# A change to a kernel

A Trainium2 kernel in raw Bass. Each change is traced through the code before it is run; then its result is given, and at the end why.

## The inputs

From the reference program:

~~~python
D_MODEL = 1024
BATCH = 1
SEQ = 128
DEPTH = 1
DEC_BATCH = 1
DEC_SEQ = 512
PAST_LEN = 128
GRID_W = 64
N_FOURIER_GROUPS = 4
FOURIER_GROUP_DIM = 128
D_FOURIER = N_FOURIER_GROUPS * FOURIER_GROUP_DIM
RWKV_HEAD_DIM = 64
D_RWKV = D_MODEL
N_RWKV_HEADS = D_RWKV // RWKV_HEAD_DIM
LORA_W = 64
LORA_A = 64
LORA_G = 128
N_DIR = 2
SHORT_CONV = 3
GN_EPS = 64e-5
N_EXPERTS = 16
CAPACITY_FACTOR = 2
D_EXPERT = 2048
LN_EPS = 1e-5
DEEPNORM_ALPHA = (2.0 * DEPTH) ** 0.25
DEEPNORM_BETA = (8.0 * DEPTH) ** -0.25
IN_WIDTHS = (D_FOURIER, 3 * D_RWKV, N_DIR * LORA_W, N_DIR * LORA_A, LORA_G, D_MODEL, D_MODEL)
D_IN = sum(IN_WIDTHS)
SPLIT_POINTS = tuple(sum(IN_WIDTHS[:i + 1]) for i in range(len(IN_WIDTHS) - 1))
kernel_name = "fnet_rwkv7_ec_moe_diffusion_step"
_drawn_inputs = setup_inputs
def setup_inputs(seed: int = 0) -> dict:
    key = jax.random.key(seed)
    ks = iter(jax.random.split(key, 40))
    nrm = lambda shape, s: jax.random.normal(next(ks), shape, jnp.float32) * s
    D, R, H, N, E, L = D_MODEL, D_RWKV, N_RWKV_HEADS, RWKV_HEAD_DIM, N_EXPERTS, DEPTH
    conv_center = jnp.zeros((SHORT_CONV, 1), jnp.float32).at[SHORT_CONV // 2].set(1.0)
    return {
        "x_prompt": nrm((BATCH, SEQ, D), 1.0),
        "x_sample": nrm((DEC_BATCH, DEC_SEQ, D), 1.0),
        "state_fwd": nrm((DEC_BATCH, L, H, N, N), 0.5),
        "state_bwd": nrm((DEC_BATCH, L, H, N, N), 0.5),
        "c": nrm((DEC_BATCH, D), 1.0),
        "c_ctx": nrm((D,), 1.0),
        "w_ada": nrm((L, D, 6 * D), 0.5 * D ** -0.5),
        "b_ada": nrm((L, 6 * D), 0.02),
        "w_in": nrm((L, D, D_IN), D ** -0.5),
        "conv_w": conv_center + nrm((L, SHORT_CONV, 3 * R), 0.2),
        "w_decay0": jax.random.uniform(next(ks), (L, N_DIR, R), jnp.float32, -6.0, -1.0),
        "w_decay_up": nrm((L, N_DIR, LORA_W, R), 0.1 * LORA_W ** -0.5),
        "a0": nrm((L, N_DIR, R), 0.1),
        "a_up": nrm((L, N_DIR, LORA_A, R), 0.1 * LORA_A ** -0.5),
        "g_up": nrm((L, LORA_G, R), LORA_G ** -0.5),
        "k_k": 0.85 + nrm((L, R), 0.05),
        "k_a": 1.0 + nrm((L, R), 0.05),
        "r_k": nrm((L, H, N), 0.1),
        "gn_g": 1.0 + nrm((L, R), 0.05),
        "gn_b": nrm((L, R), 0.02),
        "w_fo": nrm((L, D_FOURIER, D), D_FOURIER ** -0.5),
        "w_ro": nrm((L, R, D), R ** -0.5),
        "w_out": nrm((L, D, D), DEEPNORM_BETA * D ** -0.5),
        "ln1_g": 1.0 + nrm((L, D), 0.05),
        "ln1_b": nrm((L, D), 0.02),
        "w_router": nrm((L, D, E), D ** -0.5),
        "w_e1": nrm((L, E, D, D_EXPERT), D ** -0.5),
        "w_e3": nrm((L, E, D, D_EXPERT), D ** -0.5),
        "w_e2": nrm((L, E, D_EXPERT, D), DEEPNORM_BETA * D_EXPERT ** -0.5),
        "ln2_g": 1.0 + nrm((L, D), 0.05),
        "ln2_b": nrm((L, D), 0.02),
    }
def setup_inputs(seed=0):
    import zlib
    import numpy as np
    out = dict(_drawn_inputs(seed))
    spreads = {}
    factors = {'state_fwd': 8.0,
     'state_bwd': 8.0,
     'w_decay_up': 7.616,
     'gn_g': 27.6,
     'gn_b': 64.0,
     'ln1_b': 2.833,
     'ln2_b': 2.772}
    for name, (base, spread) in spreads.items():
        noise = np.random.default_rng([zlib.crc32(name.encode()), seed]).standard_normal(out[name].shape)
        drawn = base * np.exp(spread * noise) if base else spread * noise
        out[name] = __import__('jax').numpy.asarray(drawn.astype(out[name].dtype))
    for name, factor in factors.items():
        out[name] = (out[name] * factor).astype(out[name].dtype)
    return out
~~~

## The kernel

This version passes the check below. Parts that the changes do not touch are left out, as marked.

~~~python
from contextlib import ExitStack
import numpy as np
import concourse.bass as bass
from concourse import mybir
F32, F32R, BF16 = mybir.dt.float32, mybir.dt.float32r, mybir.dt.bfloat16
ALU = mybir.AluOpType
ACT = mybir.ActivationFunctionType
P = 128
DM = 1024
KD = DM // P
LAT, CTX = 512, 128
TOK = LAT + CTX
NT = TOK // P
CT = NT - 1
HD = 64
# ... lines 16 to 18 left out
NE = 16
DE = 2048
CAP_L, CAP_C = 2 * LAT // NE, 2 * CTX // NE
CAP = CAP_L + CAP_C
FQ = 4
FW = DE // FQ
LEVELS = 7
DECAY = float(np.exp(-0.5))
ALPHA = float(2.0 ** 0.25)
# ... lines 28 to 57 left out
    c["iota_slot"] = np.tile(np.arange(1, CAP + 1, dtype=np.float32), (P, 1))
# ... lines 59 to 61 left out
def front_phase(nc, d, ident, x, hT, lora):
    CW, CP, NR = 256, 4, 6
    RW = CP * CW
    NL = 3 * P
    with ExitStack() as ctx:
        sb = lambda n, s: ctx.enter_context(nc.sbuf_tensor(n, s, F32))
        sem = lambda n: ctx.enter_context(nc.semaphore(n))
# ... lines 69 to 71 left out
        bias, mod = sb("b_ada_sb", [P, NR, CW]), sb("mod_sb", [P, NR, CW])
# ... lines 73 to 78 left out
        wide = [ctx.enter_context(nc.psum_tensor(f"ps_in{j}", [P, 1024], F32)) for j in range(4)]
# ... lines 80 to 83 left out
        s_mtr, s_mt, s_out = sem("s_modT_tr"), sem("s_modT"), sem("s_mod_out")
        s_w, s_dft = sem("s_w_first"), sem("s_dft")
        s_tr, s_ht = sem("s_x_tr"), [sem("s_hT_dve"), sem("s_hT_act")]
# ... lines 87 to 168 left out
            def turn_x(k):
                if k >= 3:
                    pe.wait_ge(s_ht[(k - 3) % 2], (k - 3) // 2 + 1)
                for t in range(NT):
                    if k == 0:
                        pe.wait_ge(s_x[t], 16)
                    last = pe.transpose(wide[k % 3][:, t * P:(t + 1) * P], x[:, t, k * P:(k + 1) * P], ident[:, :])
                last.then_inc(s_tr, 1)
# ... lines 177 to 257 left out
def scan_phase(nc, d, ident, hT, lora, spare):
    NG, NPROB = NT, 4
    ORDER = [0, 3, 1, 2, 4]
    POS = {g: n for n, g in enumerate(ORDER)}
    GROUPS, CHUNKS, BANKS = ((0, 2), (2, 4), (4, 5)), (slice(0, 4, 3), slice(1, 3, 1), slice(4, 5, 1)), ((0, 1), (2, 3), (4, 5))
# ... lines 263 to 267 left out
    HALVES = (slice(0, HD), slice(HD, P))
# ... lines 269 to 275 left out
    with ExitStack() as ctx:
        sb = lambda n, s, dt=F32: ctx.enter_context(nc.sbuf_tensor(n, s, dt))
        sem = lambda n: ctx.enter_context(nc.semaphore(n))
# ... lines 279 to 287 left out
        sg = [sb(f"sg{n}", [P, TOK]) for n in range(2)]
        rate = [sb(f"rate{n}", [P, TOK]) for n in range(2)]
        G, e1, e2 = sb("G_T", [P, TOK]), sb("e1_T", [P, TOK]), sb("e2_T", [P, TOK])
        AR = [[sb(f"AR{m}{n}", [P, NT, 2, P]) for n in range(2)] for m in range(2)]
        K = [sb(f"K{n}", [P, TOK]) for n in range(2)]
        B = [sb(f"B{n}", [P, TOK]) for n in range(2)]
# ... lines 294 to 298 left out
        TT, M = [spare[:, n * NG * NPROB * P:(n + 1) * NG * NPROB * P].rearrange("p (g q n) -> p g q n", g=NG, q=NPROB)
# ... lines 300 to 304 left out
        S = [[sb(f"S{m}{n}", [P, P]) for n in range(2)] for m in range(2)]
# ... lines 306 to 320 left out
        s_turn, s_kk, s_pe_turn = sem("s_turn"), sem("s_kk"), sem("s_pe_turn")
# ... lines 322 to 334 left out
        s_mu, s_yc, s_ysq, s_g, s_gs, s_var, s_vare, s_std, s_yg, s_ygo = (
            sem("s_mean_mm"), sem("s_y_centred"), sem("s_y_sq"), sem("s_g_mm"), sem("s_g_sb"), sem("s_var_mm"),
            sem("s_var_eps"), sem("s_std"), sem("s_yg"), sem("s_yg_out"))
        block = ctx.enter_context(nc.Block())
        rows = [("conv_w", 0, 0, 72), ("w_decay0", 1, 0, 16), ("a0", 1, 16, 16), ("k_k", 1, 32, 8), ("k_a", 1, 40, 8),
                ("r_k", 1, 48, 8), ("gn_g", 1, 56, 8), ("gn_b", 1, 64, 8)]
# ... lines 341 to 581 left out
        def _(pe):
# ... lines 583 to 710 left out
            def part(i, m, n, kind):
                at, k = i * 2 * NT + 2 * CHAIN.index(n), CHAIN.index(n) - 1
                for dr in range(2):
# ... lines 714 to 716 left out
                    if kind == "X":
                        if c != CT:
                            pe.wait_ge(s_sp, i * 2 * CT + 2 * n + dr + 1)
                        for h in range(2):
                            cs = slice(h * HD, (h + 1) * HD)
                            last = pe.matmul(X[:, cs], NRR[:, p0 + h, 0, :], Vt[m][:, c, cs], start=(c == CT or h == 0), stop=(c == CT),
                                             skip_group_check=True)
# ... lines 724 to 726 left out
                    if kind == "U":
                        pe.wait_ge(s_xs, at + dr + 1)
                        for h in range(2):
                            cs = slice(h * HD, (h + 1) * HD)
# ... lines 731 to 736 left out
            def output(m, c):
                Y = F[0][:, c * P:(c + 1) * P]
                for dr in range(2):
                    for h in range(2):
                        p, cs = NPROB * POS[c] + 2 * dr + h, slice(h * HD, (h + 1) * HD)
                        pe.matmul(Y[cs, :], U(dr, c)[:, cs], NRR[:, p, 2, :], start=(dr == 0), stop=False, skip_group_check=True)
                        last = pe.matmul(Y[cs, :], Vt[m][:, c, cs], NRR[:, p, 1, :], start=False, stop=(c == CT and dr == 1),
                                         skip_group_check=True)
                if c != CT:
                    for dr in range(2):
                        last = pe.matmul(Y, Sp(dr, c), AR[m][dr][:, c, 1, :], start=False, stop=(dr == 1), skip_group_check=True)
                return last
            def body(i, m, first, last):
# ... lines 750 to 789 left out
                for dr in range(2):
                    last_ = pe.transpose(bank(5)[:, dr * P:(dr + 1) * P], Sctx[dr][:, :], ident[:, :])
# ... lines 792 to 799 left out
        def _(v):
# ... lines 801 to 839 left out
            def operands(i, m, dr, which):
                for n in which:
                    e = (e1, e2)[(3 * dr + n) % 2]
                    v.wait_ge(s_e, 6 * i + 3 * dr + n + 1)
                    if n == 0:
                        ins = v.tensor_tensor(AR[m][dr][:, :, 1, :], chunks(r), chunks(e), ALU.mult)
                    elif n == 1:
                        ins = v.scalar_tensor_tensor(AR[m][dr][:, :, 0, :], chunks(kk), -1.0, chunks(e), ALU.mult, ALU.mult)
                    else:
                        v.tensor_tensor(K[dr][:, :], K[dr][:, :], e[:, :], ALU.mult)
                        ins = v.tensor_tensor(B[dr][:, :], rate[dr][:, :], e[:, :], ALU.mult)
# ... lines 851 to 853 left out
            def front(n, i, m):
                if n in (J_R, J_K, J_V):
# ... lines 856 to 865 left out
                    for c0, c1 in wide:
                        ins = v.scalar_tensor_tensor(dst[:, c0:c1 - 1], ps[:, c0 + 1:c1], cur[m][:, C_CONV2 + n:C_CONV2 + n + 1],
# ... lines 868 to 914 left out
            def masks(i, n):
                g = ORDER[n]
                for dr in range(2):
                    for h in range(2):
                        p = NPROB * n + 2 * dr + h
                        src = b_pair(p)
# ... lines 921 to 926 left out
            def state(i, m, n):
                for dr in range(2):
# ... lines 929 to 931 left out
                    for h in range(2):
                        hs = slice(h * HD, (h + 1) * HD)
                        src, e = b_chain(dr, c)[hs, 2 * P + h * HD:2 * P + (h + 1) * HD], eT[m][hs, dr, 0, c:c + 1]
                        if c == CT:
                            ins = v.tensor_scalar(Sctx[dr][hs, hs], src, e, None, ALU.mult)
# ... lines 937 to 943 left out
            def body(i, m, first, last):
# ... lines 945 to 950 left out
                for rd in range(TOP):
                    for b in range(NGR):
# ... lines 953 to 955 left out
                        if rd < TOP - 1:
                            v.wait_ge(s_dtt, i * NS + n + 1)
                            if rd < TOP - 2:
                                v.tensor_tensor(wide_of(TD, b), wide_of(TD, b), ps_of(b_z(b), b), ALU.add).then_inc(s_tt, 1)
                            else:
                                for hs in HALVES:
                                    ins = v.tensor_tensor(TT[hs, CHUNKS[b], :, hs], wide_of(TD, b)[hs], ps_of(b_z(b), b)[hs], ALU.add)
                                ins.then_inc(s_tt, 1)
                            v.wait_ge(s_dt, i * ND + n + 1)
                            v.tensor_tensor(wide_of(T, b), wide_of(T, b), ps_of(b_dt(b), b), ALU.add).then_inc(s_t, 1)
# ... lines 966 to 972 left out
def merge_phase(nc, d, ident, hT, x1, h2, affT, posT):
    G1, SH2, SC2 = 2 * DM, 3 * DM, 4 * DM
    with ExitStack() as ctx:
        sb = lambda n, s: ctx.enter_context(nc.sbuf_tensor(n, s, F32))
        sem = lambda n: ctx.enter_context(nc.semaphore(n))
# ... lines 978 to 994 left out
        s_w, s_wo, s_vec, s_x = [sem("s_w_merge0"), sem("s_w_merge1")], sem("s_w_out"), sem("s_vec"), sem("s_x_again")
# ... lines 996 to 1006 left out
        def _(sp):
            def load(i, j):
                for n, (src, col) in enumerate(w_src):
                    sp.dma_start(w[j][n][:, :, :], src[:, :, bass.ds(col + (2 * i + j) * P, P)]).then_inc(s_w[j], 16)
# ... lines 1011 to 1016 left out
            for t in range(NT):
                src = d["x_sample"][0, t * P:(t + 1) * P, :] if t < CT else d["x_prompt"][0]
                sp.dma_start(x1[:, t, :], src).then_inc(s_x, 16)
            for j in range(2):
                for dst, col in ((g1b, G1), (sc2, SC2), (sh2, SH2)):
                    sp.dma_start(dst[j][:, :], d["mod"][j:j + 1, col:col + DM].to_broadcast([P, DM])).then_inc(s_vec, 16)
            sp.dma_start(lng[:, :], d["ln1_g"].to_broadcast([P, DM])).then_inc(s_vec, 16)
            sp.dma_start(lnb[:, :], d["ln1_b"].to_broadcast([P, DM])).then_inc(s_vec, 16)
# ... lines 1025 to 1028 left out
            for t in range(NT):
                sp.wait_ge(s_h2, t + 1)
                sp.dma_start(d["x1"][t * P:(t + 1) * P, :], x1[:, t, :]).then_inc(s_x1, 16)
                sp.dma_start(d["h2"][t * P:(t + 1) * P, :], h2[:, t, :]).then_inc(s_x1, 16)
            sp.wait_ge(s_x1, 2 * 16 * NT)
        @block.scalar
        def _(act):
            with act.Fori(0, KD // 2) as i:
                for j in range(2):
                    act.wait_ge(s_mt, 2 * i + j + 1)
                    for n in range(2):
                        act.wait_ge(s_mm, 8 * i + 4 * j + n + 1)
                        act.activation(gate[n][:, :], F[n][:, 0:TOK], ACT.Sigmoid).then_inc(s_gate, 1)
# ... lines 1042 to 1044 left out
            for t in range(NT):
# ... lines 1046 to 1048 left out
                act.activation(h2T[t % 2][:, :, :], F[t % 2][:, :].rearrange("p (k n) -> p k n", k=KD), ACT.Copy).then_inc(s_h2s, 1)
# ... lines 1050 to 1054 left out
        def _(pe):
            with pe.Fori(0, KD // 2) as i:
                for j in range(2):
                    pe.wait_ge(s_w[j], 64 * i + 64)
# ... lines 1059 to 1097 left out
        def _(v):
            v.sem_inc(s_mt, 1)
            with v.Fori(0, KD // 2) as i:
                for j in range(2):
# ... lines 1102 to 1106 left out
                    v.tensor_tensor(mT[:, bass.ds(2 * i + j, 1), :].rearrange("p a n -> p (a n)"), gate[0][:, :], gate[1][:, :],
                                    ALU.add).then_inc(s_mt, 1)
            v.wait_ge(s_vec, 16 * 8)
            v.wait_ge(s_x, 16 * NT)
            for j in range(2):
                v.tensor_scalar(sc2[j][:, :], sc2[j][:, :], 1.0, None, ALU.add)
            for t in range(NT):
                j = t // CT
                y = h2[:, t, :]
# ... lines 1116 to 1118 left out
                v.scalar_tensor_tensor(x1[:, t, :], x1[:, t, :], ALPHA, y, ALU.mult, ALU.add)
# ... lines 1120 to 1125 left out
                v.tensor_scalar(mv[:, 2:3], mv[:, 1:2], LN_EPS, None, ALU.add).then_inc(s_st, 1)
# ... lines 1127 to 1129 left out
                v.tensor_scalar(x1[:, t, :], x1[:, t, :], mv[:, 0:1], mv[:, 3:4], ALU.subtract, ALU.mult)
# ... lines 1131 to 1133 left out
                v.tensor_tensor(x1[:, t, :], x1[:, t, :], lnb[:, :], ALU.add)
# ... lines 1135 to 1137 left out
                v.tensor_tensor(y, y, sh2[j][:, :], ALU.add).then_inc(s_h2, 1)
            for t in range(NT):
                if t == 0:
                    v.wait_ge(s_lg, NT)
                v.tensor_reduce(sm[:, 2:3], F[2][:, t * NE:(t + 1) * NE], mybir.AxisListType.X, ALU.max)
                v.drain()
                v.tensor_scalar(sm[:, 0:1], sm[:, 2:3], -1.0, None, ALU.mult).then_inc(s_mx, 1)
                v.wait_ge(s_ex, t + 1)
                v.reciprocal(sm[:, 3:4], sm[:, 1:2])
                v.drain()
                v.tensor_scalar(affT[:, t, 0:NE], affT[:, t, 0:NE], sm[:, 3:4], None, ALU.mult)
            v.drain().then_inc(s_af, 1)
            v.wait_ge(s_at, 1)
            v.memset(ones[:, :], 1.0)
            v.tensor_copy(work[:, :], F[3][0:NE, 0:TOK])
            v.drain()
            for c0, c1, cap in ((0, LAT, CAP_L), (LAT, TOK, CAP_C)):
                for _ in range(cap // 8):
                    v.max(top8[:, :], work[:, c0:c1])
                    v.drain()
                    v.match_replace(work[:, c0:c1], top8[:, :], work[:, c0:c1], -1.0)
                    v.drain()
            v.tensor_scalar(mask[:, :], work[:, :], 0.0, None, ALU.is_lt)
            v.drain()
            for c0, c1 in ((0, LAT), (LAT, TOK)):
                v.tensor_tensor_scan(pos[:, c0:c1], ones[:, c0:c1], mask[:, c0:c1], float(CAP_L if c0 else 0), ALU.mult, ALU.add)
            v.drain()
            v.tensor_tensor(pos[:, :], pos[:, :], mask[:, :], ALU.mult).then_inc(s_pos, 1)
            v.wait_ge(s_pt, 1)
# ... lines 1167 to 1245 stand in the diff
            sp.wait_ge(s_ln2, 32)
            for j in range(2):
# ... lines 1248 to 1304 stand in the diff
                if not last:
# ... lines 1306 to 1314 stand in the diff
        def _(pe):
            def slots(n):
                pe.wait_ge(s_sel, n + 1)
# ... lines 1318 to 1325 stand in the diff
                if h == 0:
                    pe.wait_ge(s_xg[j], 16 * n + 16)
                if m == 0:
                    pe.wait_ge(s_ids, n + 1)
                else:
                    pe.wait_ge(s_xt, 4 * n + m)
# ... lines 1332 to 1460 stand in the diff
    with ExitStack() as ctx:
        sb = lambda n, s, dt=F32: ctx.enter_context(nc.sbuf_tensor(n, s, dt))
        sem = lambda n: ctx.enter_context(nc.semaphore(n))
        x = sb("x_summed", [P, NT, DM])
        stats, mv = sb("ln2_stats", [P, NT, 2, 6]), sb("ln2_mv", [P, NT, 4])
        s_x = [sem(f"s_x_summed{t}") for t in range(NT)]
        s_st, s_sd, s_rs, s_sc = sem("s_ln2_var"), sem("s_ln2_std"), sem("s_ln2_root"), sem("s_ln2_scaled")
        s_fin, s_out = [sem(f"s_final{t}") for t in range(NT)], sem("s_final_out")
        block = ctx.enter_context(nc.Block())
        @block.sync
        def _(sp):
            for t in range(NT):
                sp.dma_start(x[:, t, :], d["x1"][t * P:(t + 1) * P, :]).then_inc(s_x[t], 16)
            for t in (0, 2, 1, 4, 3):
                sp.wait_ge(s_fin[t], 1)
                dst = d["y_sample"][0, t * P:(t + 1) * P, :] if t < CT else d["y_prompt"][0]
                sp.dma_start(dst, x[:, t, :]).then_inc(s_out, 16)
            sp.wait_ge(s_out, 16 * NT)
        @block.scalar
        def _(act):
            for t in range(NT):
                act.wait_ge(s_st, t + 1)
                act.activation(mv[:, t, 2:3], mv[:, t, 2:3], ACT.Sqrt).then_inc(s_sd, 1)
                if t in ASIDE:
                    act.wait_ge(s_rs, t + 1)
                    act.activation(x[:, t, :], x[:, t, :], ACT.Copy, scale=mv[:, t, 3:4]).then_inc(s_sc, 1)
        @block.gpsimd
        def _(g_):
            for n, t in enumerate(ASIDE):
                g_.wait_ge(s_sc, n + 1)
                g_.tensor_tensor(x[:, t, :], x[:, t, :], lnb[:, :], ALU.add).then_inc(s_fin[t], 1)
        @block.vector
        def _(v):
            for t in range(NT):
# ... lines 1495 to 1500 left out
                v.tensor_scalar(mv[:, t, 2:3], mv[:, t, 1:2], EPS, None, ALU.add).then_inc(s_st, 1)
                v.scalar_tensor_tensor(x[:, t, :], x[:, t, :], mv[:, t, 0:1], lng[:, :], ALU.subtract, ALU.mult)
# ... lines 1503 to 1505 left out
                if t not in ASIDE:
                    v.scalar_tensor_tensor(x[:, t, :], x[:, t, :], mv[:, t, 3:4], lnb[:, :], ALU.mult, ALU.add).then_inc(s_fin[t], 1)
def layer(nc, d):
    sb = lambda ctx, n, s: ctx.enter_context(nc.sbuf_tensor(n, s, F32))
    with ExitStack() as whole:
        ident = sb(whole, "ident_sb", [P, P])
        h_both = sb(whole, "h_both", [P, KD * TOK])
        hT = h_both[:, :].rearrange("p (k t) -> p k t", k=KD)
        h2 = h_both[:, :].rearrange("p (t n) -> p t n", t=NT)
        affT, posT = sb(whole, "affT", [P, NT, NE]), sb(whole, "posT", [P, NT, NE])
        with ExitStack() as mixer:
            x1 = sb(mixer, "x1", [P, NT, DM])
            with ExitStack() as lo:
                lora = [sb(lo, f"lora{n}", [P, TOK]) for n in range(3)]
                first = nc.free_semaphores[0]
                front_phase(nc, d, ident, x1, hT, lora)
                nc.sync.sem_clear(range(first, nc.free_semaphores[0]))
                scan_phase(nc, d, ident, hT, lora, x1[:, :, :].rearrange("p t n -> p (t n)"))
            merge_phase(nc, d, ident, hT, x1, h2, affT, posT)
        with ExitStack() as late:
            ln2 = [sb(late, f"x_gathered{j}", [P, DM]) for j in range(2)]
# ... lines 1527 to 1533 left out
def kernel(**inputs):
# ... lines 1535 to 1542 left out
    for name, shape in OUTPUTS:
        d[name] = nc.dram_tensor(f"out_{name}", shape, F32, kind="ExternalOutput").ap()
    d["mod"] = nc.dram_tensor("mod_scratch", (2, 6 * DM), F32).ap()
# ... lines 1546 to 1548 left out
    d["h2"] = nc.dram_tensor("h2_scratch", (TOK, DM), F32).ap()
# ... lines 1550 to 1552 left out
~~~

## The check

Each version is built for the chip and then run in the instruction-level simulator with its race detector on. The run must end, and the outputs must be finite and agree with the reference within bounds. A version can fail by a data race, a semaphore race, a deadlock, NaN or inf, wrong values, a read of memory that it has not written, or a refusal by the build. The simulator fills memory that was never written with NaN and refuses most reads of bytes that still belong to an earlier tile.

## Change 1, to the kernel above

~~~diff
--- before.py
+++ after.py
@@ -1167,79 +1167,90 @@
             v.tensor_copy(posT[:, :, 0:NE], F[2][:, 512:512 + NT * NE].rearrange("p (t e) -> p t e", t=NT))
 def expert_phase(nc, d, ident, affT, posT, spare):
     G2 = 5 * DM
-    NST, FK, NR = 2 * FQ, FW // P, NE // 2
+    NR, HF, KQ = NE // 2, 2, 4
+    FH, FK = DE // HF, DE // HF // P
+    NBUF, STEP, ROUND = 8, 6, 24
     W1, W3, W2 = range(3)
+    A, B = slice(0, CAP_L), slice(CAP_L, CAP)
+    GRP = [slice(32 * g, 32 * g + CAP_C) for g in range(4)]
+    UP, DOWN = slice(HD, P), slice(0, HD)
     with ExitStack() as ctx:
         sb = lambda n, s, dt=F32: ctx.enter_context(nc.sbuf_tensor(n, s, dt))
         sem = lambda n: ctx.enter_context(nc.semaphore(n))
-        pair = lambda n, s: [sb(f"{n}_{x}", s, F32R) for x in ("hi", "lo")]
-        shape = [[P, KD, FW], [P, KD, FW], [P, FK, DM]]
-        with ExitStack() as landing:
-            raw = [[landing.enter_context(nc.sbuf_tensor(f"w{n}_raw{j}", sh, F32)) for j in range(2)] for n, sh in zip((1, 3, 2), shape)]
-        low_of = [[sb(f"w{n}_lo{j}", sh, F32R) for j in range(2)] for n, sh in zip((1, 3, 2), shape)]
-        high_of = [sb(f"w{n}_hi", sh, F32R) for n, sh in zip((1, 3, 2), shape)]
+        raw = [sb(f"w_piece{b}", [P, KQ, DM]) for b in range(NBUF)]
         iota, tokid = sb("iota_slot_sb", [P, CAP]), sb("tok_id_sb", [P, NT])
         cur, colv = sb("slot_cur", [P, NT, 2]), sb("gate_tok", [P, NT, 2, 2])
         sel_l, sel_c = sb("sel_lat", [P, CT, 2, CAP_L]), sb("sel_ctx", [P, 2, CAP_C])
-        xT = [pair(f"xT{j}", [P, KD, CAP]) for j in range(2)]
+        xT = [sb(f"xT{j}", [P, KD, CAP]) for j in range(2)]
         slot_tok = [sb(f"slot_tok{j}", [CAP, 1], mybir.dt.uint32) for j in range(2)]
+        row = [sb(f"row_out{j}", [CAP, 1], mybir.dt.uint32) for j in range(2)]
         xg = [t[0:CAP, :] for t in spare]
-        gt = [sb(f"gate_slot{j}", [CAP, 2]) for j in range(2)]
-        gN = sb("gate_slot_next", [CAP, 2])
-        hs = [sb(f"hidden{j}", [CAP, FW]) for j in range(2)]
-        hT = pair("hiddenT", [P, FK, CAP])
-        ye = [sb(f"ye{j}", [CAP, DM + 2]) for j in range(2)]
+        gt, gN = [[sb(f"{n}{j}", [CAP, 2]) for j in range(2)] for n in ("gate_slot", "gate_slot_next")]
         g2row = sb("gate2_slot", [CAP, DM])
-        row = [sb(f"row_out{j}", [CAP, 1], mybir.dt.uint32) for j in range(2)]
-        psH = [ctx.enter_context(nc.psum_tensor(f"ps_h{j}", [P, 1024], F32)) for j in range(2)]
-        psY = ctx.enter_context(nc.psum_tensor("ps_y", [P, 1024], F32))
-        psT = ctx.enter_context(nc.psum_tensor("ps_t", [P, 512], F32))
+        sg, sgB = sb("sigmoid_lat", [P, FH]), sb("sigmoid_ctx", [P, 512])
+        hid, hidB = sb("hidden_lat", [CAP_L, FH]), sb("hidden_ctx", [HD, 512])
+        hT = sb("hiddenT", [P, FK, CAP])
+        ye = [sb(f"ye{j}", [CAP, DM]) for j in range(2)]
+        psA = ctx.enter_context(nc.psum_tensor("ps_h_lat", [P, FH], F32))
+        psB = ctx.enter_context(nc.psum_tensor("ps_h_ctx", [P, 512], F32))
+        psT = ctx.enter_context(nc.psum_tensor("ps_t", [P, 1024], F32))
+        psY = ctx.enter_context(nc.psum_tensor("ps_y_lat", [P, 512], F32))
+        psYB = ctx.enter_context(nc.psum_tensor("ps_y_ctx", [P, 512], F32))
         psG = ctx.enter_context(nc.psum_tensor("ps_gather", [P, 512], F32))
-        s_raw = [[sem(f"s_w{n}_landed{j}") for j in range(2)] for n in (1, 3, 2)]
-        s_hi, s_lo = [[sem(f"s_w{n}_{x}") for n in (1, 3, 2)] for x in ("hi", "split")]
-        s_used = [sem("s_w1_used"), sem("s_w3_used"), sem("s_w2_used")]
+        s_raw, s_used = [sem(f"s_piece{b}") for b in range(NBUF)], sem("s_pieces_used")
         s_cst, s_turn, s_fetch, s_g2 = sem("s_moe_const"), sem("s_load_turn"), sem("s_fetch_turn"), sem("s_gate2")
         s_sel, s_id, s_ids, s_xtr, s_xt = sem("s_sel"), sem("s_slot_mm"), sem("s_slot_tok"), sem("s_x_turned"), sem("s_xT")
         s_xg = [sem("s_x_gathered0"), sem("s_x_gathered1")]
-        s_sg, s_hh, s_tr, s_hth, s_ht, s_ye = (sem("s_sigmoid"), sem("s_hidden"), sem("s_hidden_tr"),
-                                               sem("s_hiddenT_hi"), sem("s_hiddenT"), sem("s_ye"))
+        s_sg, s_hh, s_tr, s_ht = sem("s_sigmoid"), sem("s_hidden"), sem("s_hidden_tr"), sem("s_hiddenT")
+        s_yc, s_ye, s_pe_turn = sem("s_y_copied"), sem("s_ye"), sem("s_pe_turn2")
         s_out, s_ln2 = [sem("s_ye_out0"), sem("s_ye_out1")], sem("s_ln2_vec")
         block = ctx.enter_context(nc.Block())
         views = [d["w_e1"][0].rearrange("e (k p) f -> p e k f", p=P), d["w_e3"][0].rearrange("e (k p) f -> p e k f", p=P),
                  d["w_e2"][0].rearrange("e (f p) n -> p e f n", p=P)]
         KH = KD // 2
+        at_zero = lambda i: isinstance(i, int) and i == 0
+        tfv = psT[:, :].rearrange("p (b n) -> p b n", b=2)[:, :, 0:FK // 2 * CAP].rearrange("p b (f c) -> p b f c", c=CAP)
         def rounds(eng, body):
             body(0, True, False)
             with eng.Fori(1, NR - 1) as i:
                 body(i, False, False)
             body(NR - 1, False, True)
+        def landed(eng, i, p):
+            b = p % NBUF
+            eng.wait_ge(s_raw[b], 16 * (3 * i + p // NBUF + 1 - (b in (4, 5))))
+        def consumed(eng, i, p):
+            early = isinstance(i, int) and ROUND * i + p < 4
+            eng.wait_ge(s_used, ROUND * i + p + (1 if early else -1))
         @block.sync
         def _(sp):
-            sp.dma_start(iota[:, :], d["iota_slot"]).then_inc(s_cst, 16)
-            sp.dma_start(tokid[:, :], d["tok_id"]).then_inc(s_cst, 16)
-            for j, (r0, r1) in enumerate(((0, CAP_L), (CAP_L, CAP))):
-                sp.dma_start(g2row[r0:r1, :], d["mod"][j:j + 1, G2:G2 + DM].to_broadcast([r1 - r0, DM])).then_inc(s_g2, 16)
-            def load(w, i, s):
-                e = bass.ds(2 * i + s // FQ, 1)
-                q = s % FQ
-                src = views[w][:, e, :, q * FW:(q + 1) * FW] if w != W2 else views[w][:, e, q * FK:(q + 1) * FK, :]
-                sp.dma_start(raw[w][s % 2][:, :, :], src.rearrange("p a k f -> p (a k) f")).then_inc(s_raw[w][s % 2], 16)
+            def load(i, p):
+                s, n = divmod(p, STEP)
+                if n < 4:
+                    e, hf, w = 2 * i + s // 2, s % 2, (W1, W3)[n % 2]
+                    src = views[w][:, bass.ds(e, 1), n // 2 * KQ:(n // 2 + 1) * KQ, hf * FH:(hf + 1) * FH]
+                else:
+                    e, hf = (2 * i - 1, 1) if s == 0 else (2 * i + (s - 1) // 2, (s - 1) % 2)
+                    f0 = hf * FK + (n - 4) * KQ
+                    src = views[W2][:, bass.ds(e, 1), f0:f0 + KQ, :]
+                sp.dma_start(raw[p % NBUF][:, :, :], src.rearrange("p a k f -> p (a k) f")).then_inc(s_raw[p % NBUF], 16)
+            def consts():
+                sp.dma_start(iota[:, :], d["iota_slot"]).then_inc(s_cst, 16)
+                sp.dma_start(tokid[:, :], d["tok_id"]).then_inc(s_cst, 16)
+                for j, rows in enumerate((A, B)):
+                    sp.dma_start(g2row[rows, :], d["mod"][j:j + 1, G2:G2 + DM].to_broadcast([rows.stop - rows.start, DM])).then_inc(s_g2, 16)
             def body(i, first, last):
-                for s in range(NST):
-                    if not (last and s >= NST - 2):
-                        for w in (W1, W3):
-                            sp.wait_ge(s_used[w], NST * i + s + 1)
-                            load(w, i + (s + 2) // NST, (s + 2) % NST)
-                    if not (first and s == 0) and not (last and s == NST - 1):
-                        sp.wait_ge(s_used[W2], NST * i + s)
+                for p in range(ROUND):
+                    if first and p in (4, 5):
+                        continue
+                    if not first or p >= NBUF:
+                        consumed(sp, i, p - NBUF)
                         sp.sem_inc(s_turn, 1)
-                        load(W2, i + (s + 1) // NST, (s + 1) % NST)
-            for s in range(2):
-                load(W1, 0, s)
-                load(W3, 0, s)
-            for s in range(2):
-                load(W2, 0, s)
+                    load(i, p)
+            consts()
             rounds(sp, body)
+            for p in (4, 5):
+                consumed(sp, NR, p - NBUF)
+                load(NR, p)
             sp.wait_ge(s_xt, 4 * NR)
             for t, name in zip(spare, ("ln2_g", "ln2_b")):
                 sp.dma_start(t[:, :], d[name].to_broadcast([P, DM])).then_inc(s_ln2, 16)
@@ -1248,57 +1259,53 @@
                 sp.wait_ge(s_out[j], 16 * NR)
         @block.scalar
         def _(act):
-            def high(w, i, s):
-                act.wait_ge(s_raw[w][s % 2], 16 * (NST // 2 * i + s // 2) + 16)
-                if not (isinstance(i, int) and NST * i + s == 0):
-                    act.wait_ge(s_used[w], NST * i + s)
-                act.activation(high_of[w][:, :, :], raw[w][s % 2][:, :, :], ACT.Copy).then_inc(s_hi[w], 1)
-            def gated(i, j):
-                act.wait_ge(s_used[W2], NST * i + (j + 1) * FQ)
-                if not (isinstance(i, int) and i == 0):
+            def turned_h(i, s):
+                act.wait_ge(s_tr, 4 * i + s + 1)
+                act.activation(hT[:, :, :].rearrange("p (b f) c -> p b f c", b=2), tfv, ACT.Copy).then_inc(s_ht, 1)
+            def sigmoid(i, s):
+                consumed(act, i, STEP * s + 3)
+                act.activation(sg[UP, :], psA[UP, :], ACT.Sigmoid)
+                for g in (2, 3):
+                    ins = act.activation(sgB[GRP[g], :], psB[GRP[g], :], ACT.Sigmoid)
+                ins.then_inc(s_sg, 1)
+            def copied(i, j):
+                consumed(act, i, (2 * j + 3) * STEP - 1)
+                if not at_zero(i):
                     act.wait_ge(s_out[j], 16 * i)
-                act.activation(ye[j][:, DM:DM + 2], gt[j][:, :], ACT.Copy)
-                act.activation(ye[j][:, 0:DM], psY[0:CAP, :], ACT.Copy, scale=gt[j][:, 0:1]).then_inc(s_ye, 1)
+                act.activation(ye[j][A, 0:512], psY[DOWN, :], ACT.Copy)
+                act.activation(ye[j][A, 512:DM], psY[UP, :], ACT.Copy)
+                for g in range(4):
+                    ins = act.activation(ye[j][B, g * 256:(g + 1) * 256], psYB[GRP[g], 0:256], ACT.Copy)
+                ins.then_inc(s_yc, 1)
             def body(i, first, last):
-                for s in range(NST):
-                    more = not (last and s == NST - 1)
-                    if more:
-                        high(W1, i, s + 1)
-                    act.wait_ge(s_used[W3], NST * i + s + 1)
-                    act.wait_ge(s_tr, NST * i + s + 1)
-                    act.activation(hs[s % 2][:, :], psH[s % 2][0:CAP, 0:FW], ACT.Sigmoid).then_inc(s_sg, 1)
-                    if more:
-                        high(W3, i, s + 1)
+                for s in range(4):
+                    if s:
+                        turned_h(i, s - 1)
+                    elif not first:
+                        turned_h(i - 1, 3)
+                    sigmoid(i, s)
                     if s == 0 and not first:
-                        gated(i - 1, 1)
-                    if s == FQ:
-                        gated(i, 0)
-                    high(W2, i, s)
-                    act.wait_ge(s_tr, NST * i + s + 3)
-                    act.activation(hT[0][:, :, :], psT[:, 0:FK * CAP].rearrange("p (f c) -> p f c", c=CAP), ACT.Copy).then_inc(s_hth, 1)
-            high(W1, 0, 0)
-            high(W3, 0, 0)
+                        copied(i - 1, 1)
+                    if s == 2:
+                        copied(i, 0)
             rounds(act, body)
-            gated(NR - 1, 1)
+            turned_h(NR - 1, 3)
+            copied(NR - 1, 1)
         @block.gpsimd
         def _(g_):
             def fetch(n):
                 g_.wait_ge(s_ids, n + 1)
                 g_.sem_inc(s_fetch, 1)
                 for j in range(2):
-                    g_.indirect_dma_start(out=xg[j][:, :], out_offset=None, in_=d["h2"],
+                    g_.indirect_dma_start(out=xg[j], out_offset=None, in_=d["h2"],
                                           in_offset=bass.IndirectOffsetOnAxis(ap=slot_tok[j][:, 0:1], axis=0)).then_inc(s_xg[j], 16)
             def add_rows(i, j):
-                g_.wait_ge(s_ye, 2 * i + j + 2)
-                g_.sem_inc(s_fetch, 1)
-                g_.tensor_copy(row[j][:, :], ye[j][:, DM + 1:DM + 2])
-                g_.tensor_tensor(ye[j][:, 0:DM], ye[j][:, 0:DM], g2row[:, :], ALU.mult)
-                g_.drain()
-                if j == 1 or not (isinstance(i, int) and i == 0):
+                g_.wait_ge(s_ye, 2 * i + j + 1)
+                if j == 1 or not at_zero(i):
                     g_.wait_ge(s_out[1 - j], 16 * i + 16 * j)
                 g_.sem_inc(s_fetch, 1)
                 g_.indirect_dma_start(out=d["x1"], out_offset=bass.IndirectOffsetOnAxis(ap=row[j][:, 0:1], axis=0),
-                                      in_=ye[j][:, 0:DM], in_offset=None, compute_op=ALU.add).then_inc(s_out[j], 16)
+                                      in_=ye[j][:, :], in_offset=None, compute_op=ALU.add).then_inc(s_out[j], 16)
             def body(i, first, last):
                 if not first:
                     add_rows(i - 1, 1)
@@ -1306,9 +1313,6 @@
                     fetch(i + 1)
                 add_rows(i, 0)
             fetch(0)
-            g_.wait_ge(s_g2, 32)
-            g_.tensor_scalar(g2row[:, :], g2row[:, :], 1.0 / ALPHA, None, ALU.mult)
-            g_.drain()
             rounds(g_, body)
             add_rows(NR - 1, 1)
         @block.tensor
@@ -1318,8 +1322,8 @@
                 for j in range(2):
                     o = KH * CAP + 2 * j
                     for t in range(CT):
-                        pe.matmul(psG[0:CAP_L, o:o + 2], sel_l[:, t, j, :], colv[:, t, j, :], start=(t == 0), stop=(t == CT - 1))
-                    last = pe.matmul(psG[CAP_L:CAP, o:o + 2], sel_c[:, j, :], colv[:, CT, j, :], start=True, stop=True)
+                        pe.matmul(psG[A, o:o + 2], sel_l[:, t, j, :], colv[:, t, j, :], start=(t == 0), stop=(t == CT - 1))
+                    last = pe.matmul(psG[B, o:o + 2], sel_c[:, j, :], colv[:, CT, j, :], start=True, stop=True)
                 last.then_inc(s_id, 1)
             def turn_x(n, m):
                 j, h = m // 2, m % 2
@@ -1332,129 +1336,152 @@
                 for k in range(KH):
                     last = pe.transpose(psG[:, k * CAP:(k + 1) * CAP], xg[j][:, (h * KH + k) * P:(h * KH + k + 1) * P], ident[0:CAP, 0:CAP])
                 last.then_inc(s_xtr, 1)
-            def split_product(out, x, w, k, ks, first, last_):
-                pe.matmul(out, x[0][:, k, :], w[0][:, k, ks], start=first, stop=False, skip_group_check=True)
-                pe.matmul(out, x[0][:, k, :], w[1][:, k, ks], start=False, stop=False, skip_group_check=True)
-                return pe.matmul(out, x[1][:, k, :], w[0][:, k, ks], start=False, stop=last_, skip_group_check=True)
-            def hidden(w, i, s):
-                pe.wait_ge(s_lo[w], NST * i + s + 1)
-                if w == W1:
-                    pe.wait_ge(s_hh, NST * i + s + 1)
-                    if s == 0:
-                        pe.wait_ge(s_xt, 4 * i + 2)
-                    if s == FQ:
-                        pe.wait_ge(s_xt, 4 * i + 4)
-                out = psH[s % 2][0:CAP, 0:FW] if w == W1 else psH[s % 2][0:CAP, FW:2 * FW]
-                for k in range(KD):
-                    last = split_product(out, xT[s // FQ], (high_of[w], low_of[w][s % 2][:, :, :]), k, slice(0, FW), k == 0, k == KD - 1)
-                last.then_inc(s_used[w], 1)
+            def hidden(i, s, kh):
+                p, x = STEP * s + 2 * kh, xT[s // 2]
+                if kh == 0:
+                    if s % 2 == 0:
+                        pe.wait_ge(s_xt, 4 * i + s + 2)
+                    if s or not at_zero(i):
+                        pe.wait_ge(s_hh, 4 * i + s)
+                landed(pe, i, p)
+                landed(pe, i, p + 1)
+                pe.sem_inc(s_pe_turn, 1)
+                w1, w3 = raw[p % NBUF], raw[(p + 1) % NBUF]
+                for q in range(KQ):
+                    k = KQ * kh + q
+                    for c in range(2):
+                        cs = slice(c * 512, (c + 1) * 512)
+                        for rows, w in ((DOWN, w3), (UP, w1)):
+                            pe.matmul(psA[rows, cs], x[:, k, A], w[:, q, cs], start=(k == 0), stop=(k == KD - 1))
+                for q in range(KQ):
+                    k = KQ * kh + q
+                    for g in range(4):
+                        w, c = (w3, w1)[g // 2], g % 2
+                        last = pe.matmul(psB[GRP[g], :], x[:, k, B], w[:, q, c * 512:(c + 1) * 512], start=(k == 0), stop=(k == KD - 1))
+                last.then_inc(s_used, 2)
             def turn(i, s):
-                pe.wait_ge(s_hh, NST * i + s + 3)
-                pe.wait_ge(s_ht, NST * i + s + 1)
+                pe.wait_ge(s_hh, 4 * i + s + 1)
+                pe.sem_inc(s_pe_turn, 1)
                 for f in range(FK):
-                    last = pe.transpose(psT[:, f * CAP:(f + 1) * CAP], hs[s % 2][:, f * P:(f + 1) * P], ident[0:CAP, 0:CAP])
+                    pe.transpose(tfv[:, f // 4, f % 4, A], hid[:, f * P:(f + 1) * P], ident[0:CAP_L, 0:CAP_L])
+                for f in range(FK):
+                    rows = GRP[f // 4]
+                    last = pe.transpose(tfv[:, f // 4, f % 4, B], hidB[rows, f % 4 * P:(f % 4 + 1) * P], ident[rows, rows])
                 last.then_inc(s_tr, 1)
             def output(i, s):
-                pe.wait_ge(s_ht, NST * i + s + 2)
-                pe.wait_ge(s_lo[W2], NST * i + s + 1)
-                if s % FQ == 0:
-                    pe.wait_ge(s_ye, 2 * i + s // FQ + 1)
-                for f in range(FK):
-                    for n in range(2):
-                        last = split_product(psY[0:CAP, n * 512:(n + 1) * 512], hT, (high_of[W2], low_of[W2][s % 2][:, :, :]), f, slice(n * 512, (n + 1) * 512),
-                                             s % FQ == 0 and f == 0, s % FQ == FQ - 1 and f == FK - 1)
-                last.then_inc(s_used[W2], 1)
+                p = STEP * (s + 1) + 4
+                hf, n = s % 2, 2 * i + s // 2
+                pe.wait_ge(s_ht, 4 * i + s + 1)
+                if hf == 0 and (s or not at_zero(i)):
+                    pe.wait_ge(s_yc, n)
+                for a in range(2):
+                    if s == 3:
+                        landed(pe, i + 1, p - ROUND + a)
+                    else:
+                        landed(pe, i, p + a)
+                    pe.sem_inc(s_pe_turn, 1)
+                    w = raw[(p + a) % NBUF]
+                    for q in range(KQ):
+                        f = KQ * a + q
+                        first, last_ = hf == 0 and f == 0, hf == 1 and f == FK - 1
+                        for c, rows in enumerate((DOWN, UP)):
+                            pe.matmul(psY[rows, :], hT[:, f, A], w[:, q, c * 512:(c + 1) * 512], start=first, stop=last_)
+                    for q in range(KQ):
+                        f = KQ * a + q
+                        first, last_ = hf == 0 and f == 0, hf == 1 and f == FK - 1
+                        for g in range(4):
+                            last = pe.matmul(psYB[GRP[g], 0:256], hT[:, f, B], w[:, q, g * 256:(g + 1) * 256], start=first, stop=last_)
+                    last.then_inc(s_used, 1)
             def body(i, first, last):
-                for s in range(NST):
-                    before = (i, s - 1) if s else None if first else (i - 1, NST - 1)
-                    hidden(W1, i, s)
-                    if before:
-                        turn(*before)
-                    hidden(W3, i, s)
-                    if s == FQ and not last:
-                        slots(i + 1)
+                for s in range(4):
+                    prev = (i, s - 1) if s else None if first else (i - 1, 3)
+                    hidden(i, s, 0)
+                    if prev:
+                        turn(*prev)
                     if s < 2:
                         turn_x(i, 2 + s)
-                    if s >= NST - 2 and not last:
-                        turn_x(i + 1, s - NST + 2)
-                    if before:
-                        output(*before)
+                    if s == 2 and not last:
+                        slots(i + 1)
+                    if s == 3 and not last:
+                        turn_x(i + 1, 0)
+                    hidden(i, s, 1)
+                    if s == 3 and not last:
+                        turn_x(i + 1, 1)
+                    if prev:
+                        output(*prev)
             slots(0)
             for m in range(2):
                 turn_x(0, m)
             rounds(pe, body)
-            turn(NR - 1, NST - 1)
-            output(NR - 1, NST - 1)
+            turn(NR - 1, 3)
+            output(NR - 1, 3)
         @block.vector
         def _(v):
-            def low(w, i, s):
-                v.wait_ge(s_hi[w], NST * i + s + 1)
-                v.tensor_tensor(low_of[w][s % 2][:, :, :], raw[w][s % 2][:, :, :], high_of[w][:, :, :], ALU.subtract).then_inc(s_lo[w], 1)
             def select(n):
                 v.tensor_copy(cur[:, :, :], posT[:, :, bass.ds(2 * n, 2)])
                 v.tensor_copy(colv[:, :, :, 0], affT[:, :, bass.ds(2 * n, 2)])
                 v.drain()
                 v.tensor_tensor(sel_l[:, :, :, :].rearrange("p t e c -> p (t e) c"),
-                                iota[:, 0:CAP_L].unsqueeze(1).broadcast_to([P, 2 * CT, CAP_L]),
+                                iota[:, A].unsqueeze(1).broadcast_to([P, 2 * CT, CAP_L]),
                                 cur[:, 0:CT, :].rearrange("p t e -> p (t e)").unsqueeze(2).broadcast_to([P, 2 * CT, CAP_L]), ALU.is_equal)
-                v.tensor_tensor(sel_c[:, :, :], iota[:, CAP_L:CAP].unsqueeze(1).broadcast_to([P, 2, CAP_C]),
+                v.tensor_tensor(sel_c[:, :, :], iota[:, B].unsqueeze(1).broadcast_to([P, 2, CAP_C]),
                                 cur[:, CT, :].unsqueeze(2).broadcast_to([P, 2, CAP_C]), ALU.is_equal).then_inc(s_sel, 1)
             def chosen(n):
                 v.wait_ge(s_id, n + 1)
                 ids = [psG[0:CAP, KH * CAP + 2 * j:KH * CAP + 2 * j + 2] for j in range(2)]
-                if not isinstance(n, int) or n > 0:
-                    v.wait_ge(s_ye, 2 * n)
-                v.tensor_copy(slot_tok[0][:, :], ids[0][:, 1:2])
-                v.tensor_copy(slot_tok[1][:, :], ids[1][:, 1:2])
-                v.tensor_copy(gt[0][:, :], ids[0])
-                v.tensor_copy(gN[:, :], ids[1]).then_inc(s_ids, 1)
+                for j in range(2):
+                    v.tensor_copy(slot_tok[j][:, :], ids[j][:, 1:2])
+                    ins = v.tensor_copy(gN[j][:, :], ids[j])
+                ins.then_inc(s_ids, 1)
             def turned(n, m):
                 j, h = m // 2, m % 2
                 v.wait_ge(s_xtr, 4 * n + m + 1)
-                ks, src = slice(h * KH, (h + 1) * KH), psG[:, 0:KH * CAP].rearrange("p (k c) -> p k c", c=CAP)
-                v.tensor_copy(xT[j][0][:, ks, :], src)
-                v.drain()
-                v.tensor_tensor(xT[j][1][:, ks, :], src, xT[j][0][:, ks, :], ALU.subtract).then_inc(s_xt, 1)
+                v.tensor_copy(xT[j][:, h * KH:(h + 1) * KH, :], psG[:, 0:KH * CAP].rearrange("p (k c) -> p k c", c=CAP)).then_inc(s_xt, 1)
+            def gate_up(i, s):
+                v.wait_ge(s_sg, 4 * i + s + 1)
+                v.tensor_tensor(hid[:, :], sg[UP, :], psA[UP, :], ALU.mult)
+                for c in range(2):
+                    v.tensor_tensor(hidB[GRP[c], :], sgB[GRP[2 + c], :], psB[GRP[2 + c], :], ALU.mult)
+                v.drain()
+                v.tensor_tensor(hid[:, :], hid[:, :], psA[DOWN, :], ALU.mult)
+                for c in range(2):
+                    ins = v.tensor_tensor(hidB[GRP[c], :], hidB[GRP[c], :], psB[GRP[c], :], ALU.mult)
+                ins.then_inc(s_hh, 1)
+            def gated(i, j):
+                v.wait_ge(s_yc, 2 * i + j + 1)
+                v.tensor_copy(row[j][:, :], gt[j][:, 1:2])
+                v.scalar_tensor_tensor(ye[j][:, :], ye[j][:, :], gt[j][:, 0:1], g2row[:, :], ALU.mult, ALU.mult).then_inc(s_ye, 1)
             def body(i, first, last):
-                for s in range(NST):
-                    more = not (last and s == NST - 1)
-                    if more:
-                        low(W1, i, s + 1)
-                    if s == 2:
-                        v.wait_ge(s_ye, 2 * i + 1)
-                        v.tensor_copy(gt[1][:, :], gN[:, :])
-                    if s == FQ - 1 and not last:
-                        select(i + 1)
-                    v.wait_ge(s_sg, NST * i + s + 1)
-                    v.tensor_tensor(hs[s % 2][:, :], hs[s % 2][:, :], psH[s % 2][0:CAP, 0:FW], ALU.mult)
-                    v.drain()
-                    v.tensor_tensor(hs[s % 2][:, :], hs[s % 2][:, :], psH[s % 2][0:CAP, FW:2 * FW], ALU.mult).then_inc(s_hh, 1)
-                    if more:
-                        low(W3, i, s + 1)
-                    if s == FQ and not last:
-                        chosen(i + 1)
+                for s in range(4):
                     if s < 2:
                         turned(i, 2 + s)
-                    if s >= NST - 2 and not last:
-                        turned(i + 1, s - NST + 2)
-                    low(W2, i, s)
-                    v.wait_ge(s_hth, NST * i + s + 1)
-                    v.tensor_tensor(hT[1][:, :, :], psT[:, 0:FK * CAP].rearrange("p (f c) -> p f c", c=CAP), hT[0][:, :, :],
-                                    ALU.subtract).then_inc(s_ht, 1)
+                    if s == 1:
+                        for j in range(2):
+                            v.tensor_copy(gt[j][:, :], gN[j][:, :])
+                        if not last:
+                            select(i + 1)
+                    if s == 2 and not last:
+                        chosen(i + 1)
+                    if s == 3 and not last:
+                        turned(i + 1, 0)
+                    gate_up(i, s)
+                    if s == 3 and not last:
+                        turned(i + 1, 1)
+                    if s == 0 and not first:
+                        gated(i - 1, 1)
+                    if s == 2:
+                        gated(i, 0)
             v.wait_ge(s_cst, 32)
             for j in range(2):
                 v.tensor_copy(colv[:, :, j, 1], tokid[:, :])
-            v.sem_inc(s_hh, 2)
-            v.sem_inc(s_tr, 2)
-            v.sem_inc(s_ht, 1)
-            v.sem_inc(s_ye, 1)
             select(0)
             chosen(0)
+            v.wait_ge(s_g2, 32)
+            v.tensor_scalar(g2row[:, :], g2row[:, :], 1.0 / ALPHA, None, ALU.mult)
             for m in range(2):
                 turned(0, m)
-            low(W1, 0, 0)
-            low(W3, 0, 0)
             rounds(v, body)
+            gated(NR - 1, 1)
 def combine_phase(nc, d, lng, lnb):
     EPS = LN_EPS / (ALPHA * ALPHA)
     ASIDE = (1, 3)
~~~

### Trace

1. Hunks in order.
   - Constants and buffers: `FQ` quarters become two halves (`FH`=1024, `FK`=8). Eight `raw` buffers of [128,4,1024] replace the hi/lo split. New are `sg`, `sgB`, `hid`, `hidB` and the `gN` pair; PSUM now holds six tensors.
   - Semaphores: `s_raw[8]`, a single `s_used`, `s_yc`, `s_pe_turn`. Helpers: `landed`, `consumed`.
   - SP: piece loads 0 to 23 per round, two tail loads, constants.
   - ACT: `turned_h`, `sigmoid`, `copied`, and a tail.
   - Pool: `add_rows` loses its multiply; the `g2row` scaling moves to Vector.
   - PE: `hidden` in two halves, `turn`, `output` over row groups.
   - Vector: no splits; `gate_up`, `gated`, tail `gated(NR - 1, 1)`.

2. SBUF. `raw` is 8 x 16 KiB = 131072 bytes per partition. The other phase tensors add about 34940, the outer ones (`ident`, `h_both`, `affT`, `posT`, `spare`) 29824. The total is near 196 KB, well below the roughly 208 KiB that the Trainium skill's SBUF page calls usable. PSUM: 2+1+2+1+1+1 = 8 banks, exactly all of them.

3. Are the packed products safe in one bank? `psA[DOWN]` covers quadrants 0-1 and `psA[UP]` quadrants 2-3; the `GRP` slices start at 0, 32, 64, 96. The Trainium skill's PSUM page makes groups in different quadrants of one bank independent, so each `start=(k == 0)` clears only its own bits. `turn` puts `hidB` rows 0:16 in bank 0 and rows 32:48 in bank 1, so those two row tiles do not share a bank. Whether the builder objects to interleaved groups without `skip_group_check` is not printed.

4. Loads and indices. Round 0 loads p=0-3, 6, 7, then 8-23. Piece 12 is the first in buffer 4; `landed` gives 16*(0+1+1-1)=16, which is right. At i=1, p=4 it gives 16*(3+0+1-1)=48: loads 12, 20 and 28, also right. W2 at s=0 takes `e = 2 * i - 1`, half 1, the previous expert's second half. Each reload waits for its predecessor's consumption, so one buffer semaphore never counts two loads in flight.

5. Count of `s_used`. `hidden` adds 2 per half, 4 per step; `output` adds 1 per `a`, 2 per call. Round 0 has four hidden steps and three outputs: 16+6=22. Each later round adds 16+8=24. With q = 24i+p, finishing piece q leaves at least q+1 for q<4 and at least q-1 from q=6 on. That is what `consumed` waits for: `ROUND * i + p + (1 if early else -1)`.

6. First trips of ACT. `sigmoid(0,0)` waits for 4, reached by `hidden(0,0,1)`. `sigmoid(0,1)` waits for 8: 4 at the end of step 0, then 6, 8. `copied(0,0)` uses p=17 and waits for 16: step 1 ends at 10, the step 2 products reach 14, `output(0,1)` reaches 16. These close.

7. Buffer reuse. Does `gate_up` overwrite `hid` under `turn`? ACT passes `s_tr` in `turned_h` before the `sigmoid` that releases Vector, so no. `turned_h` rewrites `hT` only after `s_tr`, and that transpose follows the previous `output` on PE, where matmuls complete in program order. `psA` is reopened only after `pe.wait_ge(s_hh, 4 * i + s)`. `psT` is rewritten after an earlier `output` waited on `s_ht`. The reads of `hid` and `hidB` follow `v.drain()`.

8. Gather and scatter. `slots(i+1)` waits on `s_sel`, issued after `turned(i,3)`, so `psG` is free. `chosen(i+1)` follows the turned rows of round i, so `slot_tok` and `xg` are past use. `copied` waits for `s_out[j]` before rewriting `ye[j]`, and `gated` follows `s_yc`, which protects `row[j]` too. `gt` is reloaded at s=1, after `gated(i-1,1)` at s=0.

9. Middle trip of the second expert. In `body(i)` at s=0, `copied(i - 1, 1)` runs `consumed(act, i, (2 * j + 3) * STEP - 1)` with argument i-1 and p=29. The value is 24(i-1)+29-1 = 24i+4. PE starts the round at 24i-2, adds 4 in `hidden(i,0,*)` and 2 in `output(i-1,3)`: 24i+4. It closes exactly, but 4 of the count come from the next round's hidden products.

10. Does the tail have those 4? After `rounds(pe, body)` the count is 22+7*24 = 190. The PE tail is `turn(NR - 1, 3)` and `output(NR - 1, 3)`; the second adds 2, giving 192. The ACT tail `copied(NR - 1, 1)` calls `consumed(act, 7, 29)`. `early` is false, since 197 is not below 4, and the wait is `s_used >= 7*24+29-1 = 196`. `hidden(NR, 0, *)` is never issued, and no other printed instruction of the phase increments `s_used`. The missing amount is exactly the four phantom pieces NR,0 to NR,3.

11. Can PE itself be held before 192? SP tail waits are 192-4-1=187 and 188, both met at 190, so the last two pieces load. `landed(pe, 8, 4)` wants 16*(24+1-1)=384: 24 loads of buffer 4 exist. `turned_h(NR-1,3)` raises `s_ht` to 32, so `output` completes. PE finishes and `s_used` rests at 192.

12. Consequence. ACT stays at 196. `s_yc` stays at 15, so Vector's `gated(NR - 1, 1)` waits for 16 without end; `s_ye` stays at 15 while Pool's `add_rows(NR - 1, 1)` needs 16; SP's `s_out[1]` never reaches 128. The phase cannot end on any schedule.

13. Weighing. Memory space, bank layout, piece indices and the reuse chains close on the printed lines. The only open alternative is a builder objection to the interleaved accumulation groups, which nothing printed supports. The certain fault is the final `copied` wait of 196 against a maximum of 192, so the forecast is a hang near the end of the expert phase.

Verdict before the run: it deadlocks (chance of passing: 3 in 100).

### Result

The version failed with a data race.

~~~text
RaceCondition: Single-core race (core 0)
WRITE(gate_slot1) without proper synchronization with prior op READ(gate_slot1) which is DVE instruction #1349, but this WRITE is only synchronized with DVE instructions through #1348.
Prior Instruction I-12202 : DVE TensorCopy wait:S[s_y_copied]>=R[DVE_tmp_12199] out=[dt.uint32@row_out1_set:[[1, 80], [1, 1]]] in=[dt.float32@gate_slot1_set+1:[[2, 80], [1, 1]]] 
Current Instruction I-12209 : DVE TensorCopy out=[dt.float32@gate_slot1_set:[[2, 80], [1, 2]]] in=[dt.float32@gate_slot_next1_set:[[2, 80], [1, 2]]] 
~~~

## Trying a fix

The message names two Vector instructions. READ #1349 is `v.tensor_copy(row[j][:, :], gt[j][:, 1:2])` in `gated(i - 1, 1)`. The later WRITE is `v.tensor_copy(gt[j][:, :], gN[j][:, :])` at s == 1, ordered only through #1348. Step 8 took program order as enough. After the drain inside `gate_up(i, 0)` come `gated(i - 1, 1)`, `turned(i, 3)` and the reload; `s_xtr` covers nothing of `gated`. The reload added by the change needs a drain, which also covers the gate read by `scalar_tensor_tensor`. The other printed reuses of `gt`, `gN` and `row` have a `gate_up` drain between. Step 10's hang is still there: tail `copied` waits for 7*24+29-1 = 196, while PE reaches 8*24 = 192. Subtracting the four absent pieces in that call alone cures it.

~~~diff
--- before.py
+++ after.py
@@ -1269,6 +1269,6 @@
                     ins = act.activation(sgB[GRP[g], :], psB[GRP[g], :], ACT.Sigmoid)
                 ins.then_inc(s_sg, 1)
-            def copied(i, j):
-                consumed(act, i, (2 * j + 3) * STEP - 1)
+            def copied(i, j, absent=0):
+                consumed(act, i, (2 * j + 3) * STEP - 1 - absent)
                 if not at_zero(i):
                     act.wait_ge(s_out[j], 16 * i)
@@ -1291,5 +1291,5 @@
             rounds(act, body)
             turned_h(NR - 1, 3)
-            copied(NR - 1, 1)
+            copied(NR - 1, 1, 4)
         @block.gpsimd
         def _(g_):
@@ -1457,4 +1457,5 @@
                         turned(i, 2 + s)
                     if s == 1:
+                        v.drain()
                         for j in range(2):
                             v.tensor_copy(gt[j][:, :], gN[j][:, :])
~~~

The drain completes both reads of `gt[1]` before the reload, and adds no count or space. The tail wait becomes 7*24+25-1 = 192, reached exactly when `output(NR - 1, 3)` ends, so `s_yc`, `s_ye` and `s_out[1]` can reach 16, 16 and 128. All other calls keep their values. The remaining risk is a later race or a value fault that the early stop hid; the other reuse chains close on the printed lines, so a pass is likely. Chance of passing: 84 in 100.

The patched version passed the check.

The run bears out both repairs together; neither hunk was tested alone, and the patched version was not run on a chip. The drain cures the race by real completion. "The reload added by the change" is inexact: the old kernel already reloaded `gt[1]` at `s == 2`. Nor does it strictly need a new drain: behind `select(i + 1)` that call's drain would serve, except in the last round.

## Why change 1 failed

The message supplies the deciding rule: issue order on Vector alone does not order a write after an earlier read. Before the change ACT read `gt[1]`, and `v.wait_ge(s_ye, 2 * i + 1)` protected its rewrite.

On a chip, likely only the checker objects to this pair. The Trainium skill calls the VectorE queue strict FIFO; its measured stale reads after writes vanish with one intervening op, and three stand here.

The trace in hindsight. Step 8 went wrong: "`gt` is reloaded at s=1, after `gated(i-1,1)` at s=0". It took issue order on Vector as completion order, looking for no drain or wait. Following `turned(i, 3)` back through PE's `turn(i, 0)` to `s_hh` would have shown that the wait ends one instruction before the read.

Steps 10 to 12 hold on the printed arithmetic, but the race in the loop rounds stopped the run before that hang could show. The patched version passes with `copied(NR - 1, 1, 4)`, which waits for 192. Step 13 erred in saying that the reuse chains close, and so in forecasting a hang as the outcome of the run.

Step 3 was also incomplete. It compared only the two `hidB` row slices, but `pe.transpose(tfv[:, f // 4, f % 4, A], ...)` reads `hid` rows 0 to 63 and writes bank 1 as well, which then also receives `hidB` rows 32 to 47. What it says of the two slices is true, but it does not show that each bank is written from one row tile only; the checker passed that code, which settles nothing about the chip.

To carry over. When a change puts a buffer's read and its later rewrite both on Vector, look for a drain or a wait between the two that covers that very read, and trace a wait back to its increment to see where its cover ends.
